# A change to a kernel

A Trainium2 kernel in raw Bass. Each change is traced through the code before it is run; then its result is given, and at the end why.

## The inputs

From the reference program:

~~~python
D_MODEL = 1024
BATCH = 1
SEQ = 512
DEPTH = 2
N_MIXERS = 2
N_A = (DEPTH + 1) // 2
N_B = DEPTH // 2
SSM_EXPAND = 2
D_INNER = SSM_EXPAND * D_MODEL
SSM_HEAD_DIM = 64
SSM_HEADS = D_INNER // SSM_HEAD_DIM
SSM_GROUPS = 8
SSM_HPG = SSM_HEADS // SSM_GROUPS
SSM_STATE = 128
CONV_K = 4
CONV_DIM = D_INNER + 2 * SSM_GROUPS * SSM_STATE
SSM_IN_DIM = D_INNER + CONV_DIM + SSM_HEADS
NORM_GROUP = D_INNER // SSM_GROUPS
CHUNK = 128
DT_MIN = 0.001
DT_MAX = 0.1
MLA_HEADS = 16
Q_LORA = 384
KV_LORA = 256
QK_NOPE = 64
QK_ROPE = 32
V_DIM = 64
QK_DIM = QK_NOPE + QK_ROPE
MLA_IN_DIM = Q_LORA + KV_LORA + QK_ROPE
ROPE_THETA = 10000.0
Q_BLOCK = 128
D_FF = 2816
EPS = 1e-6
DEPTH_2 = 1
HEAD_DIM = 64
BLOCK = 128
SWA_Q_HEADS = 8
SWA_KV_HEADS = 2
SWA_GROUP = SWA_Q_HEADS // SWA_KV_HEADS
WINDOW = 128
SWA_WIDTH = SWA_Q_HEADS * HEAD_DIM
KV_WIDTH = SWA_KV_HEADS * HEAD_DIM
LRU_WIDTH = D_MODEL // 4
LRU_BLOCKS = 8
LRU_BLOCK_W = LRU_WIDTH // LRU_BLOCKS
CONV_WIDTH = 4
LRU_C = 8.0
def setup_inputs(seed=0):
    out = dict(first_inputs(seed))
    for name, value in second_inputs(seed + 1).items():
        if name != "x":
            out[name + "_2"] = value
    return out
def setup_inputs(seed=0):
    import zlib
    import numpy as np
    out = dict(_drawn_inputs(seed))
    spreads = {}
    factors = {'mla_q_a_norm': 5.921,
     'mla_kv_a_norm': 3.462,
     'mla_q_norm': 5.507,
     'mla_k_norm': 5.454,
     'lru_ba_2': 64.0,
     'lru_bx_2': 50.66,
     'b_router_group_2': 18.292,
     'b_router_expert_2': 53.933,
     'norm_ffn_2': 2.84,
     'sinks_2': 3.836,
     'conv_b_2': 5.262}
    for name, (base, spread) in spreads.items():
        noise = np.random.default_rng([zlib.crc32(name.encode()), seed]).standard_normal(out[name].shape)
        drawn = base * np.exp(spread * noise) if base else spread * noise
        out[name] = jnp.asarray(drawn.astype(out[name].dtype))
    for name, factor in factors.items():
        out[name] = (out[name] * factor).astype(out[name].dtype)
    return out
~~~

## The kernel

This version passes the check below. Parts that the changes do not touch are left out, as marked.

~~~python
import concourse.bass as bass
import concourse.mybir as mybir
from concourse.alu_op_type import AluOpType as ALU
F32 = mybir.dt.float32
F32R = mybir.dt.float32r
I32 = mybir.dt.int32
ACT = mybir.ActivationFunctionType
AX = mybir.AxisListType.X
P = 128
T = 512
NT = T // P
D = 1024
KD = D // P
# ... lines 14 to 20 left out
CONV_TILES = CONV_DIM // P
# ... lines 22 to 34 left out
BLOCKS = N_EXPERTS + EXTRA
# ... lines 36 to 43 left out
def span(n):
    return slice(n * P, (n + 1) * P)
def flat(t):
    return t.rearrange("p a b -> p (a b)")
SHARED = {}
for shared, names in (("lru scalar", ("w hi by scalar", "lru u", "lru gate a", "lru gate x", "lru a", "lru a2", "lru tanh", "root", "gelu")),
                      ("lru vector", ("lru margin", "lru conv", "log a", "gated x", "one less a2", "lru", "lam", "decay rate", "csp", "slopes")),
                      ("logs", ("softplus a", "log")),
                      ("set", ("const", "gates set", "window set", "pick", "rotate")),
                      ("lists", ("angle", "logits")),
                      ("expert tensor", ("h turned", "ranked", "listed", "x turned", "gate row", "rows turned", "gate up", "hidden turned", "expert down")),
                      ("expert scalar", ("h natural", "x natural", "expert act", "rows hi", "hidden hi", "expert out", "gate natural", "combined a", "y square",
                                         "y log", "y rms")),
                      ("expert vector", ("route", "slots", "overflow", "choice", "placed", "gate diag", "expert lo", "expert prod", "rows lo", "hidden lo", "combined",
                                         "y sum", "y final")),
                      ("row scores", ("top", "less", "sum")),
                      ("head scalar", ("sq q", "sq k", "v stored", "rr log", "rr")),
                      ("head vector", ("sums", "normal")),
# ... lines 62 to 67 stand in the diff
class Kernel:
    def __init__(self, nc, ins, out, values):
        self.nc, self.d, self.out = nc, ins, out
        self.values, self.seen, self.counts, self.sems = values, {}, {}, {}
        self.te, self.ve, self.ae, self.ge, self.se = nc.tensor, nc.vector, nc.scalar, nc.gpsimd, nc.sync
# ... lines 73 to 81 left out
    def up(self, name, key, by=1):
        sem = self.sem(name)
        name, full = SHARED.get(name, name), name
        self.counts[name] += by
        self.seen[full, key] = self.counts[name]
        return sem, by
    def at(self, name, key):
        sem = self.sem(name)
        if self.values:
            return sem, self.values[name, key]
        return sem, 1
    def last(self, name):
        return self.sem(name), self.counts[SHARED.get(name, name)]
# ... lines 95 to 106 left out
        at = self.base
# ... lines 108 to 110 left out
    def col(self, name, n, count=1):
        t, r = self.col_at[name]
        return self.cols[:, t, r + n:r + n + count]
    def h(self, n):
        return self.h_hi[:, n, :], self.h_lo[:, n, :]
# ... lines 116 to 120 left out
def plan(k):
    d = k.d
    k.unit_at = {}
    def ffn(l, i):
        wg, wu, wd = d["ffn_w_gate"][l, i], d["ffn_w_up"][l, i], d["ffn_w_down"][l, i]
        units = []
        for half in range(2):
# ... lines 128 to 130 left out
            for b in range(0, KD * HALF_FF, KD):
                sources, at = [], b
                while at < b + KD:
                    m, n = divmod(at, HALF_FF)
                    count = min(HALF_FF - n, b + KD - at)
                    sources.append((rows[n * P:(n + count) * P, span(m)], (at - b) * P, P, 0))
# ... lines 137 to 162 left out
    for stage, units in (("ffn00", ffn(0, 0)), ("ssm", ssm), ("ffn01", ffn(0, 1)), ("ffn10", ffn(1, 0)), ("mla", mla),
# ... lines 164 to 174 left out
def split_pool(k, first, last):
    ge = k.ge
    for u in range(first, min(last, len(k.units))):
        ge.wait_ge(*k.at(f"load {u % SLOTS}", u))
        ge.tensor_scalar(k.w_hi[:, u % SLOTS, :], k.raw[:, u % SLOTS, :], 1.0, 0.0, ALU.mult, ALU.add).then_inc(*k.up("w hi", u))
def split_scalar(k, u):
    ae = k.ae
    ae.wait_ge(*k.at(f"load {u % SLOTS}", u))
    ae.activation(k.w_hi[:, u % SLOTS, :], k.raw[:, u % SLOTS, :], ACT.Copy).then_inc(*k.up("w hi by scalar", u))
def split_vector(k, u):
    if u < len(k.units):
        k.ve.wait_ge(*k.at("w hi by scalar" if u in k.by_scalar else "w hi", u))
        k.ve.tensor_tensor(k.w_lo[:, u % SLOTS, :], k.raw[:, u % SLOTS, :], k.w_hi[:, u % SLOTS, :].bitcast(F32), ALU.subtract).then_inc(*k.up("split", u))
def block(k, u, b, bank, x, first, stop):
    te = k.te
    x_hi, x_lo = x
    hi, lo = k.w_hi[:, u % SLOTS, span(b)], k.w_lo[:, u % SLOTS, span(b)]
    te.matmul(k.bank[bank][:, :], hi, x_hi, start=first, stop=False)
    te.matmul(k.bank[bank][:, :], hi, x_lo, start=False, stop=False)
    return te.matmul(k.bank[bank][:, :], lo, x_hi, start=False, stop=stop)
def matmul_unit(k, u, banks, rhs, start=True, stop=True):
    te = k.te
    _, kt, mt = k.units[u]
    te.wait_ge(*k.at("split", u))
    for m, b in enumerate(banks):
# ... lines 200 to 206 stand in the diff
    for n in range(KD):
        te.wait_ge(*k.at("h hi", (stage, n)))
        te.wait_ge(*k.at("h lo", (stage, n)))
        for u, b in zip(us, banks):
# ... lines 211 to 216 stand in the diff
def norm_tensor(k, stage):
    te = k.te
    te.wait_ge(*k.at("summed", (stage, KD - 1)))
    te.matmul(k.bank[7][:, :], k.ones[:, :], k.nacc[:, :], start=True, stop=True).then_inc(*k.up("ones read", stage))
def exp_tables(k):
    k.ae.preload_act_table_set("natural_log_exp_and_others")
def inverse_rms_scalar(k, stage, n, bank):
    ae = k.ae
    ae.wait_ge(*k.at("ones read", stage))
    ae.activation(k.nr[:, :], k.bank[bank][:, :], ACT.Ln, bias=k.eps[:, 0:1], scale=1.0 / n).then_inc(*k.up("log", stage))
    ae.wait_ge(*k.last("log"))
    ae.activation(k.nr[:, :], k.nr[:, :], ACT.Exp, scale=-0.5).then_inc(*k.up("inverse rms", stage))
def norm_slot(k, n):
    return (k.nht, k.nsq)[n % 4 // 2][:, n % 2, :]
def norm_vector(k, stage, scale, shift):
    ve = k.ve
    ve.wait_ge(*k.at("inverse rms", stage))
    for n in range(KD + 1):
        if n < KD:
# ... lines 236 to 238 left out
            ve.scalar_tensor_tensor(norm_slot(k, n), k.x[:, n, :], scale(n), k.nr[:, :], ALU.mult, ALU.mult).then_inc(*k.up("scaled", (stage, n)))
        if n:
            ve.wait_ge(*k.at("h hi", (stage, n - 1)))
            ve.scalar_tensor_tensor(k.h_lo[:, n - 1, :], norm_slot(k, n - 1), shift(n - 1), k.h_hi[:, n - 1, :].bitcast(F32), ALU.add,
                                    ALU.subtract).then_inc(*k.up("h lo", (stage, n - 1)))
def norm_scalar(k, stage, shift, between=None):
    ae = k.ae
    exp_tables(k)
    inverse_rms_scalar(k, stage, D, 7)
    for n in range(KD):
        if between:
            between(n)
        ae.wait_ge(*k.at("scaled", (stage, n)))
        ae.activation(k.h_hi[:, n, :], norm_slot(k, n), ACT.Identity, bias=shift(n)).then_inc(*k.up("h hi", (stage, n)))
def clear_squares(k, following):
    k.ve.wait_ge(*k.at("ones read", k.before[following]))
    k.ve.memset(k.nacc[:, :], 0.0).then_inc(*k.up("summed", (following, "clear")))
def residual_vector(k, tag, m, bank, gate, following=None, rows=None):
    ve = k.ve
# ... lines 258 to 263 left out
    if following:
        follow_vector(k, m, following)
def follow_vector(k, m, following):
    ve = k.ve
    if following not in SHIFTED:
        ve.wait_ge(*k.last("x"))
        ve.wait_ge(*k.at("h hi", (following, m)))
        ve.scalar_tensor_tensor(k.h_lo[:, m, :], k.x[:, m, :], gain(k, following, m), k.h_hi[:, m, :].bitcast(F32), ALU.mult, ALU.subtract).then_inc(*k.up("h lo", (following, m)))
    ve.wait_ge(*k.at("square", (following, m)))
    ve.wait_ge(*k.last("summed"))
    ve.tensor_tensor(k.nacc[:, :], k.nacc[:, :], k.nsq[:, m % 2, :], ALU.add).then_inc(*k.up("summed", (following, m)))
def residual_scalar(k, tag, m, following):
    ae = k.ae
    ae.wait_ge(*k.at("x", (tag, m)))
    if following not in SHIFTED:
        ae.activation(k.h_hi[:, m, :], k.x[:, m, :], ACT.Copy, scale=gain(k, following, m)).then_inc(*k.up("h hi", (following, m)))
    if m >= 2:
        ae.wait_ge(*k.at("summed", (following, m - 2)))
    ae.activation(k.nsq[:, m % 2, :], k.x[:, m, :], ACT.Square).then_inc(*k.up("square", (following, m)))
def tables(k):
    d = k.d
    rows = [("norm_w", d["norm_w"].rearrange("a b (k p) -> (a b k) p", p=P), 48),
            ("ssm_conv_b", d["ssm_conv_b"].rearrange("a (k p) -> (a k) p", p=P), 32),
            ("ssm_norm_w", d["ssm_norm_w"].rearrange("a (k p) -> (a k) p", p=P), 16),
            ("q_a", d["mla_q_a_norm"].rearrange("a (k p) -> (a k) p", p=P), 3),
            ("kv_a", d["mla_kv_a_norm"].rearrange("a (k p) -> (a k) p", p=P), 2),
            ("norm_mix", d["norm_mix_2"].rearrange("a (k p) -> (a k) p", p=P), 8),
# ... lines 291 to 310 left out
def setup_tiles(k):
    sb = k.sb
    k.bank = [k.nc.alloc_psum_tensor(f"bank{b}", [P, T], F32) for b in range(8)]
    k.x = sb("x", [P, KD, T])
    k.h_at = k.base
    k.h_hi = sb("h_hi", [P, KD, T], F32R)
    k.h_lo = sb("h_lo", [P, KD, T], F32R)
# ... lines 318 to 323 left out
    k.nsq = sb("norm_sq", [P, 2, T])
    k.sum_at = k.base
    k.nacc = sb("norm_acc", [P, T])
    k.nht = sb("norm_ht", [P, 2, T])
    k.norm_end = k.base
    k.ident = sb("ident", [P, P])
# ... lines 330 to 334 left out
    k.cols = sb("cols", [P, 3, P])
    k.eps = sb("eps", [P, 1])
# ... lines 337 to 344 left out
    k.stage_at = k.base
    k.xn = sb("x_natural", [P, NT, D])
    k.table = sb("table", [P, 3, P])
    k.masks = sb("masks", [P, 5 * P])
    k.base = k.stage_at
# ... lines 350 to 355 stand in the diff
    for n, value in enumerate((NEG, 0.0, 0.0, 0.0, NEG)):
        ge.memset(masks[:, span(n)], value).then_inc(*k.up("const", ("mask", n)))
    ge.wait_ge(*k.last("const"))
    ge.affine_select(out=k.ident[:, :], in_=k.ident[:, :], compare_op=ALU.not_equal, fill=1.0, base=0, pattern=[[-1, P]],
                     channel_multiplier=1).then_inc(*k.up("const", "ident"))
    ge.affine_select(out=k.causal01[:, :], in_=k.causal01[:, :], compare_op=ALU.is_ge, fill=0.0, base=0, pattern=[[1, P]],
                     channel_multiplier=-1).then_inc(*k.up("const", "causal01"))
# ... lines 363 to 369 stand in the diff
        k.se.dma_start(k.xn[:, tt, :], k.d["x"][0, span(tt), :]).then_inc(*k.up("load x", tt, 16))
def setup_scalar(k, placed):
# ... lines 372 to 421 stand in the diff
    k.base = k.mod_end_at if with_mod else k.stage_at
    k.g_hi = k.sb("g_hi", [P, HALF_FF, T], F32R)
    k.g_lo = k.sb("g_lo", [P, HALF_FF, T], F32R)
    k.act = k.sb("act", [P, T])
    k.prod = k.sb("prod", [P, T])
# ... lines 427 to 430 left out
GATE_BANKS, UP_BANKS, DOWN_BANKS = (0, 1), (2, 3), (4, 5)
# ... lines 432 to 438 left out
    u0 = k.unit_at[stage]
    split_pool(k, u0 + 2, u0 + 2 * HALF_UNITS + 2)
def ffn_tensor(k, stage):
    te = k.te
    for half in range(2):
        u0, down = ffn_units(k, stage, half)
        for j in range(HALF_FF):
# ... lines 446 to 459 stand in the diff
        te.wait_ge(*k.at("g lo", (stage, half, HALF_FF - 2)))
        for m in range(KD):
            if m >= 2:
                te.wait_ge(*k.at("taken down", ((stage, half), m - 2)))
            elif half:
# ... lines 465 to 480 left out
def ffn_scalar(k, stage, mod_tiles=None):
    ae = k.ae
    for half in range(2):
        u0, down = ffn_units(k, stage, half)
        for j in range(HALF_FF):
            if mod_tiles:
                mod_load(k, mod_tiles[half], j, half)
            if (stage, half, j) == ("ffn00", 1, 1):
                small_loads(k)
            if j:
                gate_hi_scalar(k, stage, half, j - 1, down)
            elif half == 0:
# ... lines 493 to 498 stand in the diff
        if mod_tiles:
            mod_load(k, mod_tiles[half], HALF_FF, half)
        for d in range(HALF_FF):
            for m in range(KD):
                if half and LAST_UNIT[m] == d:
                    residual_scalar(k, (stage, 1), m, NEXT[stage])
def gate_hi_scalar(k, stage, half, j, down):
    ae = k.ae
    ae.wait_ge(*k.at("prod", (stage, half, j)))
    if half and j == 0:
        ae.wait_ge(*k.at("unit", down - 2 * HALF_FF - 1))
    ae.activation(k.g_hi[:, j, :], k.prod[:, :], ACT.Copy).then_inc(*k.up("g hi", (stage, half, j)))
def ffn_vector(k, stage, mod_tiles=None):
    ve = k.ve
    for half in range(2):
        u0, down = ffn_units(k, stage, half)
# ... lines 515 to 521 stand in the diff
                ve.wait_ge(*k.at("inverse rms", stage))
            ve.wait_ge(*k.at("unit", u0 + 2 * j))
            if half or j:
                ve.wait_ge(*k.last("prod"))
            ve.tensor_tensor(k.act[:, :], k.bank[GATE_BANKS[j % 2]][:, :], k.nr[:, :], ALU.mult).then_inc(*k.up("scaled gate", (stage, half, j)))
            split_vector(k, u0 + 2 * j + 3)
# ... lines 528 to 535 left out
        for d in range(HALF_FF):
            split_vector(k, down + d + 2)
# ... lines 538 to 541 left out
def gate_prod_vector(k, stage, half, j, u0):
    ve = k.ve
# ... lines 544 to 547 left out
    ve.tensor_tensor(k.prod[:, :], k.act[:, :], k.bank[UP_BANKS[j % 2]][:, :], ALU.mult).then_inc(*k.up("prod", (stage, half, j)))
def gate_lo_vector(k, stage, half, j):
    ve = k.ve
    ve.wait_ge(*k.at("g hi", (stage, half, j)))
    ve.wait_ge(*k.last("prod"))
    ve.tensor_tensor(k.g_lo[:, j, :], k.prod[:, :], k.g_hi[:, j, :].bitcast(F32), ALU.subtract).then_inc(*k.up("g lo", (stage, half, j)))
NORM_AT = {"ffn00": 0, "ssm": 1, "ffn01": 2, "ffn10": 3, "mla": 4, "ffn11": 5}
def mod_tiles(k):
    k.base = k.stage_at
# ... lines 557 to 562 stand in the diff
    ae = k.ae
    if (tiles, j) != ((0, 1), 0):
        before = (tiles, j - 1) if j else ((tiles[0] - 2, tiles[1] - 2), HALF_FF)
        ae.wait_ge(*k.at("mod added", before))
    else:
# ... lines 568 to 571 left out
    ve = k.ve
# ... lines 573 to 578 left out
def mod_sum_tensor(k, first, last):
    te = k.te
    te.wait_ge(*k.at("mod added", ((6, 7), HALF_FF)))
    for n in range(first, last):
        ins = te.matmul(k.bank[7 if n < MOD_EARLY else 0][:, n:n + 1], k.mod_acc[:, span(n)], k.ones[:, 0:1], start=True, stop=True)
    ins.then_inc(*k.up("mod summed", last))
def mod_take_vector(k, first, last):
    ve = k.ve
    ve.wait_ge(*k.at("mod summed", last))
    ve.tensor_tensor(k.mod[:, first:last], k.bank[7 if first < MOD_EARLY else 0][:, first:last], k.col("b_mod", first, last - first), ALU.add).then_inc(*k.up("mod", ("sum", last)))
def mod_end_vector(k):
    ve = k.ve
# ... lines 591 to 598 left out
    te = k.te
# ... lines 600 to 603 left out
def projection_vector(k, tag, u0, gate, bank=lambda m: DOWN_BANKS[m % 2]):
    clear_squares(k, NEXT[tag])
    for m in range(KD):
        split_vector(k, u0 + m + 2)
        k.ve.wait_ge(*k.at("unit", u0 + m))
        residual_vector(k, tag, m, bank(m), gate(m), NEXT[tag])
def projection_scalar(k, tag, u0):
    for m in range(KD):
        residual_scalar(k, tag, m, NEXT[tag])
def softplus_scalar(k, e, u, z, ready, key):
    ae = k.ae
# ... lines 615 to 617 left out
    ae.activation(e, e, ACT.Exp, scale=-1.0).then_inc(*k.up("softplus a", (key, 1)))
    ae.wait_ge(*k.at("softplus v", (key, 1)))
    ae.activation(u, u, ACT.Ln).then_inc(*k.up("softplus a", (key, 2)))
def softplus_vector(k, out, z, e, u, t, key, name):
    ve = k.ve
# ... lines 623 to 627 left out
    ve.tensor_tensor(t, e, t, ALU.subtract).then_inc(*k.up("softplus v", (key, 2)))
# ... lines 629 to 633 left out
def ssm_tiles(k):
# ... lines 635 to 652 left out
    k.ec = k.nacc[:, :].rearrange("p (a b) -> p a b", a=HG)
    k.conv = k.nsq
    k.gate_rms = flat(k.cte[:, :, :])
    k.yy = k.nht
    rows = lambda t: flat(t)[0:SSM_HEADS, :]
# ... lines 658 to 683 left out
        before = (g, c - 2) if c >= 2 else (g - 1, c + 2)
# ... lines 685 to 689 left out
def ssm_pool(k):
    ge = k.ge
    ge.wait_ge(*k.at("x", (("ffn00", 1), KD - 1)))
    ge.memset(k.pick[:, :], 0.0).then_inc(*k.up("pick", 0))
    ge.wait_ge(*k.last("pick"))
    ge.affine_select(out=k.pick[:, :], in_=k.pick[:, :], compare_op=ALU.not_equal, fill=1.0, base=-(P - 1), pattern=[[0, P]],
                     channel_multiplier=1).then_inc(*k.up("pick", 1))
    split_pool(k, k.unit_at["ssm"] + 2, ssm_unit(k, 1, 2))
    for g in range(GROUPS):
        for s in range(6):
# ... lines 700 to 706 left out
            if 1 <= s <= 3:
# ... lines 708 to 712 left out
                ge.tensor_tensor(k.cte[:, :, :], k.ec, k.grp[:, g % 2, 3, span(s)].unsqueeze(1).broadcast_to([P, HG, P]), ALU.mult).then_inc(*k.up("cte", (g, s)))
            if g + 1 == GROUPS and s in (2, 4):
                split_pool(k, ssm_unit(k, GROUPS, s + 2), ssm_unit(k, GROUPS, s + 3))
            if s == 4 and g + 1 < GROUPS:
                ge.wait_ge(*k.at("gate square", (g, 1)))
# ... lines 718 to 722 left out
def ssm_output_pool(k, g):
    ge = k.ge
    for j in range(2):
        ge.wait_ge(*k.at("y hi", (g, j)))
        ge.tensor_tensor(k.y_lo[:, 2 * g + j, :], k.yy[:, j, :], k.y_hi[:, 2 * g + j, :].bitcast(F32), ALU.subtract).then_inc(*k.up("y lo", (g, j)))
def ssm_unit(k, g, n):
    return k.unit_at["ssm"] + 1 + g * 6 + n
def ssm_tensor(k):
    te = k.te
    u0 = k.unit_at["ssm"]
# ... lines 733 to 741 left out
        ins = te.transpose(k.bank[5][:, P + c * SSM_HEADS:P + (c + 1) * SSM_HEADS], k.acs_t[:, span(c)], k.ident[0:SSM_HEADS, 0:SSM_HEADS])
# ... lines 743 to 747 left out
    te.matmul(k.bank[6][:, 0:P], k.pick[:, :], flat(k.acs_n[:, :, :]), start=True, stop=True).then_inc(*k.up("acs end", 0))
# ... lines 749 to 751 left out
    for g in range(GROUPS):
        for s in range(6):
# ... lines 754 to 757 left out
            if g + 1 < GROUPS:
# ... lines 759 to 761 left out
                for n in range(KD):
# ... lines 763 to 765 left out
                    if s == 5 and n == 5:
                        te.wait_ge(*k.at("gate added", g))
                        te.matmul(k.bank[3][:, :], k.ones[:, :], flat(k.lt[:, :, :]), start=True, stop=True).then_inc(*k.up("gate sum", g))
# ... lines 769 to 771 left out
            if s == 4 and g + 1 == GROUPS:
                te.wait_ge(*k.at("gate square", (g, 1)))
                te.matmul(k.bank[3][:, :], k.ones[:, :], flat(k.lt[:, :, :]), start=True, stop=False)
                te.matmul(k.bank[3][:, :], k.ones[:, :], flat(k.seg[:, :, :]), start=False, stop=True).then_inc(*k.up("gate sum", g))
# ... lines 776 to 791 left out
    te = k.te
# ... lines 793 to 803 left out
        ins = block(k, u, n, SSM_OUT_BANKS[m], (k.y_hi[:, t, :], k.y_lo[:, t, :]), t == 0, t == 2 * KD - 1)
    if end == KD:
        ins.then_inc(*k.up("unit", u))
def ssm_products_tensor(k, g, c):
    te = k.te
    grp = k.grp[:, g % 2]
    if g or c:
        before = (g, c - 1) if c else (g - 1, NT - 1)
# ... lines 812 to 817 left out
    te.matmul(k.bank[2][:, 2 * P:3 * P], grp[:, 2, span(c)], grp[:, 3, span(c)], start=True, stop=True).then_inc(*k.up("X", (g, c)))
    if c == 0 and g:
        te.wait_ge(*k.at("gate log", g - 1))
    te.transpose(k.bank[3][:, 0:P], grp[:, 2, span(c)], k.ident[:, :]).then_inc(*k.up("B", (g, c)))
def ssm_outputs_tensor(k, g, c):
    te = k.te
# ... lines 824 to 834 left out
        ins = te.matmul(o, k.xdt[:, h, :], k.lt[:, h, :], start=c == 0, stop=True)
    ins.then_inc(*k.up("Y", (g, c)))
    if c < NT - 1:
        te.wait_ge(*k.at("nat", (g, c)))
        te.wait_ge(*k.at("xde", (g, c)))
        te.matmul(k.bank[7][:, 0:2 * P], k.nat[:, :], flat(k.xde[:, :, :]), start=True, stop=True).then_inc(*k.up("BX", (g, c)))
def ssm_scalar(k):
    ae, d = k.ae, k.d
    u0 = k.unit_at["ssm"]
    exp_tables(k)
    inverse_rms_scalar(k, "ssm", D, 7)
    ae.wait_ge(*k.at("load small", "all"))
# ... lines 847 to 857 left out
    ae.activation(flat(k.cd_all[:, :, :]), k.bank[6][:, 0:P], ACT.Exp).then_inc(*k.up("decay", 0))
    ae.activation(flat(k.dte_n[:, :, :]), flat(k.dte_n[:, :, :]), ACT.Exp).then_inc(*k.up("decay", 1))
# ... lines 860 to 865 left out
    for g in range(GROUPS):
        for s in range(6):
# ... lines 868 to 873 left out
            if s < 4:
# ... lines 875 to 877 left out
                ae.activation(k.nat[:, :], k.bank[3][:, 0:P], ACT.Copy).then_inc(*k.up("nat", (g, s)))
# ... lines 879 to 887 left out
            if s == 4:
# ... lines 889 to 891 left out
                for j in range(2):
                    ae.activation(flat((k.lt, k.seg)[j][:, :, :]), k.yy[:, j, :], ACT.Square).then_inc(*k.up("gate square", (g, j)))
            if s == 5:
# ... lines 895 to 898 left out
                ae.activation(k.gate_rms, k.bank[3][:, :], ACT.Ln, bias=k.eps[:, 0:1], scale=1.0 / (2 * P)).then_inc(*k.up("gate log", g))
                ae.wait_ge(*k.last("gate log"))
                ae.activation(k.gate_rms, k.gate_rms, ACT.Exp, scale=-0.5).then_inc(*k.up("gate rms", g))
# ... lines 902 to 911 left out
    u0 = ssm_unit(k, GROUPS, 0)
# ... lines 913 to 915 left out
    ae = k.ae
    ae.wait_ge(*k.at("seg", (g, c)))
    ae.activation(k.seg[:, :, :], k.seg[:, :, :], ACT.Exp).then_inc(*k.up("decays", (g, c)))
def ssm_output_scalar(k, g):
    ae = k.ae
    for j in range(2):
        ae.wait_ge(*k.at("y scaled", (g, j)))
        ae.activation(k.y_hi[:, 2 * g + j, :], k.yy[:, j, :], ACT.Copy).then_inc(*k.up("y hi", (g, j)))
def ssm_tile(g, n):
    return [2 * g, 2 * g + 1, 16 + g, 24 + g][n]
def ssm_take_scalar(k, g, n):
    ae = k.ae
# ... lines 928 to 930 left out
    else:
# ... lines 932 to 934 left out
        ae.activation(k.conv[:, n % 2, :], k.u[:, n % 2, CONV_K - 1:], ACT.Identity, bias=k.col("ssm_conv_b", tile),
                      scale=k.col("ssm_conv_w", CONV_TILES * 3 + tile)).then_inc(*k.up("conv tap", (g, n)))
def ssm_silu_scalar(k, g, n):
    ae = k.ae
# ... lines 939 to 945 left out
def ssm_vector(k):
    ve = k.ve
    u0 = k.unit_at["ssm"]
    split_vector(k, u0 + 2)
    ve.wait_ge(*k.at("x", (("ffn00", 1), KD - 1)))
# ... lines 951 to 953 left out
    ve.wait_ge(*k.at("load small", "all"))
    for e in range(2):
        rows = slice(e * HEAD_P, (e + 1) * HEAD_P)
# ... lines 957 to 969 left out
    for c in range(NT):
        ve.tensor_tensor_scan(k.acs_t[:, span(c)], k.ones[0:SSM_HEADS, :], k.z_t[:, span(c)], 0.0, ALU.mult, ALU.add).then_inc(*k.up("acs", c))
# ... lines 972 to 977 left out
    ve.tensor_copy(flat(k.dt_n[:, :, :]), k.bank[5][:, 0:P]).then_inc(*k.up("acs", "dt"))
    ve.tensor_copy(flat(k.acs_n[:, :, :]), k.bank[5][:, P:2 * P]).then_inc(*k.up("acs", "natural"))
# ... lines 980 to 983 left out
    ve.tensor_tensor(flat(k.dte_n[:, :, :]), k.bank[6][:, 0:P], flat(k.acs_n[:, :, :]), ALU.subtract).then_inc(*k.up("end set", 0))
# ... lines 985 to 988 left out
    ve.tensor_tensor(flat(k.dte_n[:, :, :]), flat(k.dte_n[:, :, :]), flat(k.dt_n[:, :, :]), ALU.mult).then_inc(*k.up("decay set", 0))
# ... lines 990 to 992 left out
    u0 = ssm_unit(k, GROUPS, 0)
# ... lines 994 to 1029 left out
    ve = k.ve
# ... lines 1031 to 1043 left out
    ve = k.ve
# ... lines 1045 to 1050 left out
        ins = ve.scalar_tensor_tensor(k.conv[:, b, :], k.u[:, b, i:i + T], k.col("ssm_conv_w", CONV_TILES * i + tile), k.conv[:, b, :], ALU.mult, ALU.add)
        ins.then_inc(*(k.up("conv", (g, n)) if i == CONV_K - 2 else k.up("conv step", (g, n, i))))
def ssm_seg_vector(k, g, c):
    ve = k.ve
# ... lines 1055 to 1059 left out
    for h in range(HG):
        ve.scalar_tensor_tensor(k.seg[:, h, :], k.acs_b[:, c % 2, h, :], k.acs_n[:, c, g * HG + h:g * HG + h + 1], k.future, ALU.subtract, ALU.add).then_inc(*k.up("seg", (g, c)))
def ssm_decays_vector(k, g, c, unit):
    ve = k.ve
# ... lines 1064 to 1082 left out
    ve = k.ve
# ... lines 1084 to 1093 left out
    ve = k.ve
# ... lines 1095 to 1102 left out
def ssm_output_vector(k, g):
    ve = k.ve
    ve.wait_ge(*k.at("gate rms", g))
    ve.wait_ge(*k.at("gate square", (g, 1)))
    for j in range(2):
        ve.scalar_tensor_tensor(k.yy[:, j, :], k.yy[:, j, :], k.col("ssm_norm_w", 2 * g + j), k.gate_rms, ALU.mult, ALU.mult).then_inc(*k.up("y scaled", (g, j)))
class RowAttention:
# ... lines 1110 to 1146 left out
    def scores_tensor(self, key, banks, q, kk, extra, before=None):
        k, te = self.k, self.k.te
# ... lines 1149 to 1158 left out
    def scores_vector(self, key, turn, banks, scale, sink=None):
        k, ve = self.k, self.k.ve
# ... lines 1161 to 1170 left out
        ve.tensor_scalar(self.less[:, turn, :], top, -scale, None, ALU.mult).then_inc(*k.up("less", key))
    def weights_scalar(self, key, turn, banks, scale, sink=None, before=None, before_banks=3):
        k, ae = self.k, self.k.ae
# ... lines 1174 to 1183 left out
        k, ve = self.k, self.k.ve
# ... lines 1185 to 1193 left out
        k, ge = self.k, self.k.ge
# ... lines 1195 to 1199 left out
        k, ve = self.k, self.k.ve
# ... lines 1201 to 1204 left out
    def turn_tensor(self, key, turn, b, bank, normal="normal weights"):
        k, te = self.k, self.k.te
        te.wait_ge(*k.at(normal, key))
        for j, i0, n, at in self.turn_banks()[b]:
# ... lines 1209 to 1215 left out
    def turned_scalar(self, key, turn, b, bank):
        k, ae = self.k, self.k.ae
        ae.wait_ge(*k.at("T", (key, b)))
        ae.activation(self.turned(self.turned_hi, turn, b), k.bank[bank][:, 0:self.turned_width(b)], ACT.Copy).then_inc(*k.up("turned hi", (key, b)))
    def turned_vector(self, key, turn, b, bank):
        k, ve = self.k, self.k.ve
        ve.wait_ge(*k.at("turned hi", (key, b)))
        ve.tensor_tensor(self.turned(self.turned_lo, turn, b), k.bank[bank][:, 0:self.turned_width(b)],
                         self.turned(self.turned_hi, turn, b).bitcast(F32), ALU.subtract).then_inc(*k.up("turned lo", (key, b)))
    def output_tensor(self, key, turn, bank, first, value):
        k, te = self.k, self.k.te
# ... lines 1227 to 1231 left out
        for m, (b, j, i, n, at) in enumerate(pieces):
# ... lines 1233 to 1248 left out
    k.gain = sb("gain", [P, 2, QK])
# ... lines 1250 to 1284 left out
def mla_tensor(k):
    te, u0 = k.te, k.unit_at["mla"]
# ... lines 1287 to 1289 left out
    te.transpose(k.bank[3][:, 0:NT], k.pos_f[:, :], k.ident[0:NT, 0:NT]).then_inc(*k.up("turned", "positions"))
# ... lines 1291 to 1305 left out
    te.wait_ge(*k.at("load mla", "all"))
# ... lines 1307 to 1343 left out
def mla_squares_tensor(k, name, m):
    bank, n = (6, LQ) if name == "q_a" else (5, LK)
    k.te.wait_ge(*k.at("square", (name, m)))
    k.te.matmul(k.bank[bank][:, :], k.ones[:, :], k.squares[name, m], start=m == 0, stop=m == n - 1).then_inc(*k.up("ones read", (name, m)))
def mla_project_tensor(k, h, name):
    te = k.te
# ... lines 1350 to 1354 left out
    for tt in range(NT):
# ... lines 1356 to 1359 left out
    te = k.te
# ... lines 1361 to 1368 left out
        for tt in range(NT):
# ... lines 1370 to 1372 left out
    at = 2 if i else 3
    return [(k.ident_r[:, :], k.causal_r[:, at * P:(at + 2) * P])]
def mla_output_tensor(k, h):
    te = k.te
    first = h % 2 == 0
# ... lines 1378 to 1383 left out
def mla_scalar(k):
    ae, d, u0 = k.ae, k.d, k.unit_at["mla"]
    ae.wait_ge(*k.at("x", (("ffn10", 1), KD - 1)))
    ae.dma_start(k.pos_row[:, :], d["positions"].rearrange("a (c p) -> (a c) p", p=P)).then_inc(*k.up("load positions", "all", 16))
    ae.dma_start(k.gain[:, 0, :], d["mla_q_norm"][0].partition_broadcast(P)).then_inc(*k.up("load gains", "all", 16))
    ae.dma_start(k.gain[:, 1, :], d["mla_k_norm"][0].partition_broadcast(P)).then_inc(*k.up("load gains", "all", 16))
    ae.dma_start(k.wq[:, :, :], d["mla_w_q_b"][0].rearrange("(k p) m -> p k m", p=P)).then_inc(*k.up("load mla", "all", 16))
    ae.dma_start(k.wkv[:, :, :], d["mla_w_kv_b"][0].rearrange("(k p) m -> p k m", p=P)).then_inc(*k.up("load mla", "all", 16))
# ... lines 1392 to 1399 left out
    ae.activation(k.rope_sq[:, :, :], k.rope_bank, ACT.Square).then_inc(*k.up("sq q", "k rope"))
# ... lines 1401 to 1414 left out
    for h in range(MLA_HEADS + 1):
# ... lines 1416 to 1430 left out
        if h and h % 2 == 0:
            ae.wait_ge(*k.at("PV", h - 1))
            ae.activation(k.o_hi[:, h // 2 - 1, :], k.bank[OUT_BANK][:, :], ACT.Copy).then_inc(*k.up("o hi", h // 2 - 1))
    projection_scalar(k, "mla", u0 + LQ + LK + 1)
def mla_square_scalar(k, name, m):
    ae, k0 = k.ae, 0 if name == "q_a" else LQ
# ... lines 1437 to 1441 left out
    ae, r = k.ae, k.latent_r[name]
# ... lines 1443 to 1445 left out
    ae.activation(r, r, ACT.Exp, scale=-0.5).then_inc(*k.up("inverse rms", name))
# ... lines 1447 to 1451 left out
    ae = k.ae
# ... lines 1453 to 1457 left out
    ae = k.ae
# ... lines 1459 to 1462 left out
    ae = k.ae
# ... lines 1464 to 1469 left out
    ae = k.ae
# ... lines 1471 to 1477 left out
    ve = k.ve
    u0 = k.unit_at["mla"]
# ... lines 1480 to 1537 left out
    ve = k.ve
    dst, rows = (k.latent[:, m, :], P) if m < LQ + LK else (k.krt[:, :], ROPE)
# ... lines 1540 to 1542 left out
    ve = k.ve
# ... lines 1544 to 1552 left out
    ve = k.ve
# ... lines 1554 to 1578 left out
    ve = k.ve
# ... lines 1580 to 1588 left out
    ve = k.ve
    by = lambda n, width: k.rr[:, n * NT:(n + 1) * NT].unsqueeze(2).broadcast_to([P, NT, width])
# ... lines 1591 to 1598 left out
    ve = k.ve
# ... lines 1600 to 1606 left out
    ge, u0 = k.ge, k.unit_at["mla"]
# ... lines 1608 to 1612 left out
    for half in range(2):
# ... lines 1614 to 1624 left out
    ge = k.ge
    x1, x2 = x[:, :, 0:HR], x[:, :, HR:ROPE]
    for n, (half, table) in enumerate(((x1, k.cos), (x2, k.sin), (x2, k.cos), (x1, k.sin))):
# ... lines 1628 to 1635 left out
    ge = k.ge
# ... lines 1637 to 1642 left out
    ge = k.ge
    hi, lo = ((k.v_first, k.v_second)[h % 2][:, half, :, 1 - h % 2, :] for half in range(2))
# ... lines 1645 to 1672 left out
    at = k.base
    k.dist = sb("dist", [P, 3 * P])
    k.window = sb("window", [P, 3 * P])
    after, k.base = k.base, at
# ... lines 1677 to 1685 left out
    at = k.base
# ... lines 1687 to 1694 left out
    after, k.base = k.base, k.h_at
# ... lines 1696 to 1700 left out
    se, d, u0 = k.se, k.d, k.unit_at["mixer"]
# ... lines 1702 to 1723 left out
    ge, u0 = k.ge, k.unit_at["mixer"]
# ... lines 1725 to 1730 left out
        ge.affine_select(out=k.window[:, :], in_=k.window[:, :], compare_op=ALU.is_ge, fill=NEG, base=base,
                         pattern=[[-sign, 3 * P]], channel_multiplier=sign).then_inc(*k.up("window set", "all"))
# ... lines 1733 to 1738 left out
        for half in range(2):
# ... lines 1740 to 1742 left out
    te, u0 = k.te, k.unit_at["mixer"]
# ... lines 1744 to 1776 left out
def mixer_step_tensor(k, s):
    te = k.te
    if s < len(HEADS):
        kind, i, x = HEADS[s]
        rows, banks, _ = rows_of(k, s)
# ... lines 1782 to 1799 left out
        rows, _, turns = rows_of(k, s - 1)
# ... lines 1801 to 1809 left out
    te = k.te
    kind, i, x = HEADS[s]
    rows, _, _ = rows_of(k, s)
# ... lines 1813 to 1824 left out
    te = k.te
# ... lines 1826 to 1830 left out
    te, u0 = k.te, k.unit_at["mixer"] + N_TILES + 1
# ... lines 1832 to 1839 left out
    te, u0 = k.te, k.unit_at["mixer"] + N_TILES + 1
# ... lines 1841 to 1854 left out
    ae, u0 = k.ae, k.unit_at["mixer"]
# ... lines 1856 to 1900 left out
def mixer_step_scalar(k, s):
    ae = k.ae
    if s < len(HEADS):
        rows, banks, _ = rows_of(k, s)
# ... lines 1905 to 1907 left out
        rows, _, turns = rows_of(k, s - 1)
# ... lines 1909 to 1926 left out
    ae = k.ae
# ... lines 1928 to 1946 left out
    ae = k.ae
# ... lines 1948 to 1952 left out
    ae = k.ae
    rows = lambda t: t[0:FOX_HEADS, :]
# ... lines 1955 to 1976 left out
        ae.activation(sc, la, ACT.Exp, scale=2.0).then_inc(*k.up("lru a2", c))
# ... lines 1978 to 1981 left out
        ae.activation(sc, sc, ACT.Sqrt, scale=-1.0).then_inc(*k.up("root", c))
# ... lines 1983 to 1986 left out
    ve = k.ve
    rows = lambda t: t[0:FOX_HEADS, :]
# ... lines 1989 to 1999 left out
    for at in (0, 32):
# ... lines 2001 to 2038 left out
    ve, u0 = k.ve, k.unit_at["mixer"]
# ... lines 2040 to 2096 left out
def mixer_step_vector(k, s):
    if s < len(HEADS):
        rows, banks, _ = rows_of(k, s)
# ... lines 2100 to 2103 left out
        before, _, turns = rows_of(k, s - 1)
# ... lines 2105 to 2110 left out
    ve = k.ve
# ... lines 2112 to 2115 left out
            ve.tensor_tensor(k.nacc[:, :], k.nacc[:, :], k.nsq[:, m % 2, :], ALU.add).then_inc(*k.up("summed", (name, m)))
def y_scale_vector(k, name):
    ve = k.ve
# ... lines 2119 to 2129 left out
EXTRAS_AT = [3 * n + 2 for n in range(EXTRA)]
PLACE_OF = [N_EXPERTS + EXTRAS_AT.index(b) if b in EXTRAS_AT else b - sum(e < b for e in EXTRAS_AT) for b in range(BLOCKS)]
# ... lines 2132 to 2213 left out
def moe_sync(k):
# ... lines 2215 to 2217 left out
    expert = {b: slice(PLACE_OF[b], PLACE_OF[b] + 1) for b in range(BLOCKS) if b not in EXTRAS_AT}
# ... lines 2219 to 2324 left out
def moe_down_tensor(k, b):
    te = k.te
    te.wait_ge(*hidden_ready(k, b))
    for half in range(2):
        te.wait_ge(*(k.at("expert out", (b - 1, half)) if b else k.at("gate natural", half)))
        out = k.bank[OUT_BANKS[half]][:, :]
        cols = slice(half * T, (half + 1) * T)
# ... lines 2332 to 2682 left out
def build(nc, ins, out, values):
# ... lines 2684 to 2733 left out
    table = {}
# ... lines 2735 to 2757 left out
~~~

## The check

Each version is built for the chip and then run in the instruction-level simulator with its race detector on. The run must end, and the outputs must be finite and agree with the reference within bounds. A version can fail by a data race, a semaphore race, a deadlock, NaN or inf, wrong values, a read of memory that it has not written, or a refusal by the build. The simulator fills memory that was never written with NaN and refuses most reads of bytes that still belong to an earlier tile. The race detector takes semaphore waits and drains, with what follows from them, as order. Queue order serves between TensorE's matmuls and transposes, except in the row-tile case below; on another engine it does not order a compute instruction's write after an earlier compute instruction's read, whatever the distance. It also counts as data races, when nothing orders them, two engines on one PSUM bank and 32-partition quadrant, reads included; two matmuls from different row tiles of one tiling mode into one bank and quadrant; and two Pool instructions in which different Q7 cores both read or both write the same 16 partitions, the cores being counted from each operand's start partition. A wait on an engine's compute instruction covers its earlier compute instructions. Most reads of SBUF or PSUM bytes last written under another tensor's name are refused, padding included.

## Change 1, to the kernel above

~~~diff
--- before.py
+++ after.py
@@ -62,6 +62,7 @@
                       ("expert load 0", ("acs load 0",)),
                       ("expert load 1", ("acs load 1",)),
                       ("expert load 2", ("acs stored",)),
+                      ("expert load 3", ("load first rows",)),
                       ("column", ("mod", "cols", "rounded", "end set", "decay set"))):
     for name in names:
         SHARED[name] = shared
@@ -200,7 +201,7 @@
         for n in range(kt):
             ins = block(k, u, n * mt + m, b, rhs(n), start and n == 0, stop and n == kt - 1)
     ins.then_inc(*k.up("unit", u))
-def first_units(k, stage, us, banks):
+def first_units(k, stage, us, banks, between=None):
     te = k.te
     for u in us:
         te.wait_ge(*k.at("split", u))
@@ -211,6 +212,8 @@
             ins = block(k, u, n, b, k.h(n), n == 0, n == KD - 1)
             if n == KD - 1:
                 ins.then_inc(*k.up("unit", u))
+        if between:
+            between(n)
 SHIFTED = ("mixer", "moe")
 def gain(k, stage, m):
     return k.col("norm_w", NORM_AT[stage] * KD + m)
@@ -350,6 +353,7 @@
 def setup_pool(k):
     ge = k.ge
     masks = k.masks
+    ge.memset(k.table[:, :, :], 0.0).then_inc(*k.up("const", "table"))
     ge.memset(k.ident[:, :], 0.0).then_inc(*k.up("const", "ident 0"))
     ge.memset(k.ones[:, :], 1.0).then_inc(*k.up("const", "ones"))
     ge.memset(k.causal01[:, :], 1.0).then_inc(*k.up("const", "causal 1"))
@@ -363,7 +367,6 @@
     for n, sign in ((1, -1), (3, 1)):
         ge.affine_select(out=masks[:, span(n)], in_=masks[:, span(n)], compare_op=ALU.is_ge, fill=NEG, base=0, pattern=[[-sign, P]],
                          channel_multiplier=sign).then_inc(*k.up("const", "masks"))
-    ge.memset(k.table[:, :, :], 0.0).then_inc(*k.up("const", "table"))
     split_pool(k, 0, 2)
 def setup_sync(k):
     for tt in range(NT):
@@ -372,50 +375,89 @@
     ae = k.ae
     ae.wait_ge(*k.at("const", "table"))
     for t, r, n, ap in placed:
-        ae.dma_start(k.table[r:r + n, t, :], ap).then_inc(*k.up("load table", "all", 16))
-    ae.wait_ge(*k.at("cols", "cols"))
+        first = (t, r) == (0, 0)
+        ae.dma_start(k.table[r:r + n, t, :], ap).then_inc(*k.up("load first rows" if first else "load table", "all", 16))
+    exp_tables(k)
+    ae.wait_ge(*k.at("cols", "first"))
     for m in range(KD):
-        residual_scalar(k, "setup", m, "ffn00")
+        ae.wait_ge(*k.at("x", ("setup", m)))
+        ae.activation(k.h_hi[:, m, :], k.x[:, m, :], ACT.Copy, scale=gain(k, "ffn00", m)).then_inc(*k.up("h hi", ("ffn00", m)))
+    for m in range(KD):
+        if m >= 2:
+            ae.wait_ge(*k.at("summed", ("ffn00", m - 2)))
+        ae.activation(k.nsq[:, m % 2, :], k.x[:, m, :], ACT.Square).then_inc(*k.up("square", ("ffn00", m)))
+    ae.wait_ge(*k.at("cols", "eps"))
+def column_scalar(k):
+    ae = k.ae
+    ae.wait_ge(*k.at("cols", "rest"))
     ae.activation(k.c_act[:, :], k.col("c", 0, KD), ACT.Silu).then_inc(*k.up("c act", "c"))
-    ae.wait_ge(*k.at("cols", "eps"))
 def small_loads(k):
     ae = k.ae
     ae.dma_start(k.small[:, 0:1], k.d["ssm_dt_bias"].rearrange("a h -> h a")).then_inc(*k.up("load small", "all", 16))
     ae.dma_start(k.small[:, 1:2], k.d["ssm_a_log"].rearrange("a h -> h a")).then_inc(*k.up("load small", "all", 16))
     ae.dma_start(k.drow[:, :], k.d["ssm_d"][0].partition_broadcast(P)).then_inc(*k.up("load small", "all", 16))
+FIRST_ROWS = 48
 def setup_tensor(k):
     te = k.te
-    te.wait_ge(*k.at("load x", NT - 1))
+    te.wait_ge(*k.at("load first rows", "all"))
+    te.wait_ge(*k.at("const", "ident"))
+    te.transpose(k.bank[7][:, 0:FIRST_ROWS], k.table[0:FIRST_ROWS, 0, :], k.ident[0:FIRST_ROWS, 0:FIRST_ROWS]).then_inc(*k.up("turned", "first rows"))
+    for tt in range(NT):
+        te.wait_ge(*k.at("load x", tt))
+    for m in range(4):
+        setup_turn_tensor(k, m)
+def setup_turn_tensor(k, m):
+    te = k.te
+    if m >= 4:
+        te.wait_ge(*k.at("x", ("setup", m - 4)))
+    for tt in range(NT):
+        ins = te.transpose(k.bank[3 + m % 4][:, span(tt)], k.xn[:, tt, span(m)], k.ident[:, :])
+    ins.then_inc(*k.up("turned", ("x", m)))
+def column_tensor(k):
+    te = k.te
     te.wait_ge(*k.at("load table", "all"))
-    te.wait_ge(*k.at("const", "table"))
+    te.wait_ge(*k.at("x", ("setup", 7)))
     for t in range(3):
-        ins = te.transpose(k.bank[0][:, span(t)], k.table[:, t, :], k.ident[:, :])
+        ins = te.transpose(k.bank[6][:, span(t)], k.table[:, t, :], k.ident[:, :])
     ins.then_inc(*k.up("turned", "table"))
-    for m in range(KD):
-        b = 1 + m % 7
-        if m == 7:
-            te.wait_ge(*k.at("x", ("setup", 0)))
-        for tt in range(NT):
-            ins = te.transpose(k.bank[b][:, span(tt)], k.xn[:, tt, span(m)], k.ident[:, :])
-        ins.then_inc(*k.up("turned", ("x", m)))
 def setup_vector(k):
     ve = k.ve
     masks = k.masks
     ve.memset(k.eps[:, :], EPS).then_inc(*k.up("cols", "eps"))
+    ve.memset(k.nacc[:, :], 0.0).then_inc(*k.up("summed", "setup"))
     ve.wait_ge(*k.at("const", "masks"))
     ve.tensor_copy(k.ident_r[:, :], k.ident[:, :]).then_inc(*k.up("rounded", "ident"))
     ve.tensor_copy(k.ones_r[:, :], k.ones[:, :]).then_inc(*k.up("rounded", "ones"))
     ve.tensor_copy(k.causal_r[:, :], masks[:, 0:5 * P]).then_inc(*k.up("rounded", "masks"))
+    ve.wait_ge(*k.at("turned", "first rows"))
+    ve.tensor_copy(k.cols[:, 0, 0:FIRST_ROWS], k.bank[7][:, 0:FIRST_ROWS]).then_inc(*k.up("cols", "first"))
+    ve.wait_ge(*k.last("cols"))
+    for m in range(KD + 1):
+        if m == 0:
+            setup_take_vector(k, 0)
+        if m + 1 < KD:
+            setup_take_vector(k, m + 1)
+        if m < 2:
+            split_vector(k, m)
+        if m < KD:
+            ve.wait_ge(*k.at("h hi", ("ffn00", m)))
+            ve.scalar_tensor_tensor(k.h_lo[:, m, :], k.x[:, m, :], gain(k, "ffn00", m), k.h_hi[:, m, :].bitcast(F32), ALU.mult,
+                                    ALU.subtract).then_inc(*k.up("h lo", ("ffn00", m)))
+    split_vector(k, 2)
+    for m in range(KD):
+        ve.wait_ge(*k.at("square", ("ffn00", m)))
+        ve.wait_ge(*k.last("summed"))
+        ve.tensor_tensor(k.nacc[:, :], k.nacc[:, :], k.nsq[:, m % 2, :], ALU.add).then_inc(*k.up("summed", ("ffn00", m)))
+def setup_take_vector(k, m):
+    ve = k.ve
+    ve.wait_ge(*k.at("turned", ("x", m)))
+    ve.tensor_copy(k.x[:, m, :], k.bank[3 + m % 4][:, :]).then_inc(*k.up("x", ("setup", m)))
+    ve.wait_ge(*k.last("x"))
+def column_vector(k):
+    ve = k.ve
     ve.wait_ge(*k.at("turned", "table"))
-    ve.tensor_copy(flat(k.cols[:, :, :]), k.bank[0][:, 0:3 * P]).then_inc(*k.up("cols", "cols"))
-    split_vector(k, 0)
-    split_vector(k, 1)
-    ve.memset(k.nacc[:, :], 0.0).then_inc(*k.up("summed", "setup"))
-    for m in range(KD):
-        ve.wait_ge(*k.at("turned", ("x", m)))
-        ve.tensor_copy(k.x[:, m, :], k.bank[1 + m % 7][:, :]).then_inc(*k.up("x", ("setup", m)))
-        follow_vector(k, m, "ffn00")
-    ve.wait_ge(*k.at("c act", "c"))
+    ve.tensor_copy(k.cols[:, 0, FIRST_ROWS:P], k.bank[6][:, FIRST_ROWS:P]).then_inc(*k.up("cols", "rest"))
+    ve.tensor_copy(flat(k.cols[:, 1:3, :]), k.bank[6][:, P:3 * P]).then_inc(*k.up("cols", "rest"))
 NEXT = {"setup": "ffn00", "ffn00": "ssm", "ssm": "ffn01", "ffn01": "ffn10", "ffn10": "mla", "mla": "ffn11", "ffn11": "mixer",
         "mixer": "moe"}
 def ffn_tiles(k, with_mod):
@@ -446,14 +488,18 @@
             gate, up = u0 + 2 * j, u0 + 2 * j + 1
             if half == 0 and j == 0:
                 if stage == "ffn00":
-                    te.wait_ge(*k.at("x", ("setup", 1)))
-                first_units(k, stage, (gate, up), (GATE_BANKS[0], UP_BANKS[0]))
-                norm_tensor(k, stage)
+                    first_units(k, stage, (gate, up), (GATE_BANKS[0], UP_BANKS[0]), lambda n: setup_turn_tensor(k, n + 4) if n < 4 else None)
+                else:
+                    first_units(k, stage, (gate, up), (GATE_BANKS[0], UP_BANKS[0]))
+                    norm_tensor(k, stage)
                 continue
             before = (stage, half, j - 2) if j >= 2 else (stage, 0, HALF_FF - 2 + j) if half else None
             if before:
                 te.wait_ge(*k.at("scaled gate", before))
             matmul_unit(k, gate, [GATE_BANKS[j % 2]], k.h)
+            if (stage, half, j) == ("ffn00", 0, 1):
+                norm_tensor(k, stage)
+                column_tensor(k)
             if before:
                 te.wait_ge(*k.at("prod", before))
             matmul_unit(k, up, [UP_BANKS[j % 2]], k.h)
@@ -493,6 +539,8 @@
                 exp_tables(k)
                 inverse_rms_scalar(k, stage, D, 7)
                 ae.preload_act_table(ACT.Silu)
+            if (stage, half, j) == ("ffn00", 0, 4):
+                column_scalar(k)
             ae.wait_ge(*k.at("scaled gate", (stage, half, j)))
             ae.activation(k.act[:, :], k.act[:, :], ACT.Silu).then_inc(*k.up("act", (stage, half, j)))
         gate_hi_scalar(k, stage, half, HALF_FF - 1, down)
@@ -515,7 +563,10 @@
         for j in range(HALF_FF):
             if j:
                 gate_prod_vector(k, stage, half, j - 1, u0)
-            split_vector(k, u0 + 2 * j + 2)
+            if (stage, half, j) != ("ffn00", 0, 0):
+                split_vector(k, u0 + 2 * j + 2)
+            if (stage, half, j) == ("ffn00", 0, 3):
+                column_vector(k)
             if j:
                 gate_lo_vector(k, stage, half, j - 1)
             elif half == 0:
@@ -557,6 +608,7 @@
     k.mod_acc = k.sb("mod_acc", [P, 6 * D])
     k.mod_end_at = k.base
 def mod_begin_vector(k):
+    k.ve.wait_ge(*k.at("c act", "c"))
     k.ve.memset(k.mod_acc[:, :], 0.0).then_inc(*k.up("mod added", "clear"))
     k.ve.wait_ge(*k.last("mod added"))
 def mod_load(k, tiles, j, half):
~~~

### Trace

1. The hunks in order.
 - SHARED: "load first rows" joins semaphore "expert load 3".
 - first_units gains `between(n)`.
 - Pool: the memset of `table` moves to the front.
 - setup_scalar: the table DMAs are split over two semaphores, and the h_hi writes go before the squares. The Silu of c moves to column_scalar.
 - setup_tensor: 48 rows go to bank 7, x turns use banks 3 to 6, and column_tensor uses bank 6.
 - setup_vector: new order of x, h_lo, splits and nacc; column_vector writes the rest of cols.
 - ffn_tensor, ffn_scalar and ffn_vector: insertions at j=0, 1, 3 and 4 of ffn00.
 - mod_begin_vector: takes over the "c act" wait.

2. Table. `memset(k.table...)` is const 1, and ACT waits for it before any table DMA. norm_w is the first entry of rows, with 48 rows; the placement loop is left out, but slot (0,0) with 48 rows matches FIRST_ROWS. PE waits "load first rows" (16) and "const","ident". The ident count also covers `ones`, filled earlier on Pool. The transpose takes [48,128] with a 48x48 identity to bank 7 columns 0:48, which is legal, and every byte is written. The remaining DMAs are awaited only by their full count through "load table","all".

3. Could the setup loop deadlock? Vector m=0 does take 0, take 1, split 0, h_lo 0. m=1 does take 2, split 1, h_lo 1; m=2 does take 3, h_lo 2. m=3 does take 4, which needs PE `between(0)`. That needs splits 0 and 1, h hi 0, h lo 0 and x 0, all earlier. m=6 does take 7, which needs `between(3)`, hence h_lo 3 from m=3. m=7 does only h_lo 7, and m=8 does nothing. ACT h_hi m needs only x m. The loop advances to its end.

4. Squares. ACT squares 0 and 1 have free nsq slots; square 2 waits summed 0. Vector waits each square and `k.last("summed")`. nacc was cleared beforehand, so the last sum is reached.

5. Banks. x turns 0 to 3 write banks 3, 4, 5 and 6; turns 4 to 7 reuse them after `x` m-4. first_units uses banks 0 and 2, neither used by setup now. The j=1 gate uses bank 1. The j=1 up uses bank 3, last read for x 4; column_tensor before it waits x 7, which covers that read. Bank 6 is read for x 7 and then rewritten behind the same wait. Bank 7 is read for "cols","first", then rewritten after summed 7, which is later on Vector. No PSUM conflict follows.

6. The late norm. At j=1 PE needs split 2, which setup_vector now performs at its end, then summed 7. Vector at j=0 waits inverse rms and only then issues split 3. PE's norm precedes unit 3, so there is no circle. Skipping split 2 at j=0 avoids a duplicate.

7. Memory overlap. xn starts at stage_at with 4*1024*4 = 16384 bytes, table takes 16384 to 17920, and masks end at 20480. g_hi starts at the same place, 2048 bytes per j, so g_hi 0 hits xn and g_hi 8 hits table. g_hi 0 follows prod 0, which needs the up product of first_units; PE finishes in program order, so all xn reads are past. g_hi 8 needs products long after column_tensor at j=1. Both overlaps close.

8. Columns and c. column_vector at j=3 writes columns 48:128 of t=0 and then t=1:3, disjoint from the first 48 columns in use. Both increments use key "rest", so ACT's wait at j=4 takes the later value. Later Vector readers inherit order through ACT results that they await. c_act must not be demanded before ACT reaches j=4. The call of mod_begin_vector is left out; mod_acc sits at stage_at, which ssm_tiles presumably reuses, so a place in ffn00 is unlikely. No printed line shows a circle.

9. x loads. The old wait was one: `te.wait_ge(*k.at("load x", NT - 1))`, value 64. The new code is `for tt in range(NT): te.wait_ge(*k.at("load x", tt))`. Does each wait have one possible set of increments? `up("load x", tt, 16)` adds to one count, and `sem(name)` takes only the name, so the values are 16, 32, 48 and 64 on one semaphore. SP issues four DMAs under `for tt in range(NT)`, with no printed wait between them. All four can be in flight.

10. The Trainium skill's page "DMA: Bandwidth & Descriptors" says that completion is not FIFO per issuing engine. It also says that two in-flight DMAs sharing a semaphore let an intermediate count be met by the later one's increments. So `>= 16` can be met by pieces of tiles 0 to 3, and the same holds for 32 and 48. The data is safe, because 64 is also awaited before the first x transpose and is the full sum. The check, however, names a wait that different increments can meet as a fault by itself. Does a line order the increments? None printed does. The multi-DMA groups "load table", "load small" and "load mla", also printed here, are awaited only at their total.

11. The shared "load first rows" semaphore: the wait for 16 happens at the kernel's start, while expert loads belong to the moe stage behind long dataflow. This one is ordered.

12. Weighing. Values, banks, memory reuse and progress all hold on the printed lines. What remains is the set of three partial waits on "load x", present on every schedule and met at the start of PE's stream. The forecast is a semaphore race report. The doubt is whether the detector treats DMAs of one queue as ordered increments, in which case the version should pass.

Verdict before the run: it fails with a semaphore race (chance of passing: 36 in 100).

### Result

The version failed with a semaphore race.

~~~text
SemaphoreRace: PE (I-159) waits for semaphore $100 load_x >= 16, which can be met by SP (I-75) (incremented it to 16) and also by SP (I-78) (incremented it to 64): on hardware the wait may pass after either.
~~~

## Trying a fix

Steps 9 and 10 found this fault. PE (I-159) waits for $100 load_x >= 16, one of four values on one semaphore that SP (I-75) to SP (I-78) raise to 64 with nothing between them. Only the full count, the value of load x key NT - 1, is unambiguous, so one wait for it must replace the loop.

~~~diff
--- before.py
+++ after.py
@@ -403,6 +403,5 @@
     te.wait_ge(*k.at("const", "ident"))
     te.transpose(k.bank[7][:, 0:FIRST_ROWS], k.table[0:FIRST_ROWS, 0, :], k.ident[0:FIRST_ROWS, 0:FIRST_ROWS]).then_inc(*k.up("turned", "first rows"))
-    for tt in range(NT):
-        te.wait_ge(*k.at("load x", tt))
+    te.wait_ge(*k.at("load x", NT - 1))
     for m in range(4):
         setup_turn_tensor(k, m)
~~~

A wait for 64 needs all four DMAs, so no other set of increments meets it, and every x transpose already came after the wait for 64, so no data order is lost. The first-rows DMA alone feeds its own wait for 16. The risk is a second fault hidden so far: likely the shared semaphore of the expert loads, an order through left-out lines around column_vector, or the place of the c act wait. Chance of passing: 77 in 100.

The patched version passed the check.

The run confirms that the full count is a wait the check accepts; the patched version was not run on a chip. No data order is added or lost, because the wait for 64 already stood before the first transpose of `k.xn`. So the program does the same work in the same order, and only the check is quiet. The change gives up nothing beyond the idle waits. The "must" in the text of the fix is too strong: a semaphore of its own for each of the four DMAs would also leave each wait with only one DMA that can meet it. The forecast's further risks were guesses at left-out lines, and none showed.

## Why change 1 failed

The rule that decides the case is in the message: a wait that different increments can meet is a race, whether or not data hangs on it. The Trainium skill's DMA page gives the hardware ground, as step 10 says.

Before the change, the single wait for the full count protected these lines. On a chip the partial waits could pass early, but nothing stands between them and the wait for that count. By the code and that page no data is at risk, so only the checker objects.

The trace in hindsight. The forecast of the trace was right, and steps 9 and 10 decided it. Step 7's "g_hi starts at the same place" holds only without `with_mod`; the printed line picks `k.mod_end_at` otherwise, and the call is left out. Step 8's "a place in ffn00 is unlikely" is a guess about an unprinted call, and its claim on later Vector readers rests on left-out lines too. Step 6 puts split 2 at the end of `setup_vector`; `split_vector(k, 2)` stands before the loop that sums the squares, which leaves the step's conclusion as it is. The result settles step 12's doubt: DMAs issued in a row from SP do not count as ordered increments. The patched version's pass also shows that the banks, the late norm and the moved "c act" wait, taken together, meet the check.

To carry over. When a change adds a wait for a partial count of several DMAs, check whether the DMAs share a semaphore while in flight together. The partial wait is a semaphore race for this check when an increment that it does not count is ordered neither after the wait nor after the increments that it counts, even when a full-count wait protects the data.
